# A change to a kernel

A Trainium2 kernel in raw Bass. Each change is traced through the code before it is run; then its result is given, and at the end why.

## The inputs

From the reference program:

~~~python
D_MODEL = 1024
BATCH = 1
SEQ = 256
DEPTH = 2
N_MIXERS = 2
N_A_LAYERS = (DEPTH + 1) // 2
N_B_LAYERS = DEPTH // 2
N_HEADS = 16
HEAD_DIM = 64
N_KV_HEADS = 4
GROUP = N_HEADS // N_KV_HEADS
IDX_HEADS = 8
IDX_DIM = 64
TOPK_MAX = 256
Q_BLOCK = 128
Q_W = N_HEADS * HEAD_DIM
KV_W = N_KV_HEADS * HEAD_DIM
IQ_W = IDX_HEADS * IDX_DIM
DSA_WIDTHS = (Q_W, KV_W, KV_W, IQ_W, IDX_DIM, IDX_HEADS)
DSA_IN = sum(DSA_WIDTHS)
DSA_SPLITS = tuple(int(s) for s in np.cumsum(DSA_WIDTHS)[:-1])
RWKV_HEAD = 64
RWKV_HEADS = D_MODEL // RWKV_HEAD
DECAY_LORA = 64
AAA_LORA = 64
GATE_LORA = 160
GN_EPS = 64e-5
D_FF = 2816
N_MOD = 9
RMS_EPS = 1e-6
kernel_name = "hybrid_dsa_rwkv7_macaron_adaln"
~~~

The reference program's inputs, by name, type and shape:

~~~text
x: float32 [1, 256, 1024]
c: float32 [1, 1024]
ada_w: float32 [2, 1024, 9216]
ada_b: float32 [2, 9216]
ffn_w_gu: float32 [2, 2, 1024, 5632]
ffn_w_down: float32 [2, 2, 2816, 1024]
dsa_w_in: float32 [1, 1024, 2120]
dsa_q_norm: float32 [1, 64]
dsa_k_norm: float32 [1, 64]
dsa_ik_norm: float32 [1, 64]
dsa_w_out: float32 [1, 1024, 1024]
rwkv_mu: float32 [1, 6, 1024]
rwkv_w_rkv: float32 [1, 3, 1024, 1024]
rwkv_w0: float32 [1, 1024]
rwkv_w1: float32 [1, 1024, 64]
rwkv_w2: float32 [1, 64, 1024]
rwkv_a0: float32 [1, 1024]
rwkv_a1: float32 [1, 1024, 64]
rwkv_a2: float32 [1, 64, 1024]
rwkv_g1: float32 [1, 1024, 160]
rwkv_g2: float32 [1, 160, 1024]
rwkv_k_k: float32 [1, 1024]
rwkv_k_a: float32 [1, 1024]
rwkv_r_k: float32 [1, 16, 64]
rwkv_ln_w: float32 [1, 1024]
rwkv_ln_b: float32 [1, 1024]
rwkv_w_out: float32 [1, 1024, 1024]
~~~

## The kernel

This version passes the check below. Parts that the changes do not touch are left out, as marked.

~~~python
import itertools
from contextlib import ExitStack
import concourse.bass as bass
from concourse import mybir
P = 128
F32 = mybir.dt.float32
F32R = mybir.dt.float32r
BF16 = mybir.dt.bfloat16
ALU = mybir.AluOpType
ACT = mybir.ActivationFunctionType
AX = mybir.AxisListType
RMS_EPS = 1e-6
def trunk(nc, a, out):
    SEQ, D = a["x"].shape[1:]
    TT = SEQ // P
    KD = D // P
    FF = a["ffn_w_down"].shape[2]
    FB = 256
    NB = FF // FB
    HD = 64
    QH = a["dsa_w_out"].shape[1] // HD
    KVH = 4
# ... lines 23 to 25 left out
    CH = 32
    NC = SEQ // CH
    RH = a["rwkv_r_k"].shape[1]
    WA, GL = a["rwkv_w1"].shape[2], a["rwkv_g1"].shape[2]
# ... lines 30 to 34 left out
    HALF = 512
# ... lines 36 to 40 left out
    ADA_FRONT = 4
# ... lines 42 to 48 left out
    with ctx:
# ... lines 50 to 52 left out
        def sem(name):
            return ctx.enter_context(nc.semaphore(name))
        top = {"at": -(-nc.sbuf_base // 64) * 64}
        def place(name, shape, dt=F32, at=None):
            size = 1
            for n in shape[1:]:
                size *= n
            size *= 2 if dt == BF16 else 4
            start = top["at"] if at is None else at
            t = nc.alloc_sbuf_tensor_at(name, shape, dt, offset=start)
            if at is None:
                top["at"] = -(-(start + size) // 32) * 32
            return t
# ... lines 66 to 71 left out
        mods = place("mods", [P, HV, HALF])
        h = place("h", [P, TT, D])
# ... lines 74 to 80 stand in the diff
        stat = place("stat", [P, 16])
        masks = place("masks", [P, 2, P])
        chunk_masks = place("chunk_masks", [P, 2, CH])
# ... lines 84 to 86 left out
        chunk_decay = place("chunk_decay", [P, KD, NC])
# ... lines 88 to 90 left out
        dn_at = top["at"]
# ... lines 92 to 97 left out
        hid = place("hid", [P, TT, FB])
# ... lines 99 to 101 left out
        xn = place("xn", [P, 2, HALF])
# ... lines 103 to 119 left out
        r0 = mods_at
        K1 = 1024
        gu_at = gu_hi_at
        gl_at = gu_hi_at + 32 * K1
        raw2_at = raw_at + 16 * K1
# ... lines 125 to 131 left out
        mix_w = place("mix_w", [P, KD, SEQ], at=gu_at + 24 * K1)
        mix_a = place("mix_a", [P, KD, SEQ], at=gl_at + 24 * K1)
        mix_g = place("mix_g", [P, KD, SEQ], at=r0)
# ... lines 135 to 142 stand in the diff
        keep = place("keep", [P, KD * SEQ], at=dn_at + 48 * K1)
        cum = place("cum", [P, KD, SEQ], at=r0 + 8 * K1)
# ... lines 145 to 151 stand in the diff
        v_tok = place("v_tok", [P, TT, D], at=r0)
        r_tok = place("r_tok", [P, TT, HALF], at=dn_at + 28 * K1)
        inv = place("inv", [P, TT, RH, CH], at=dn_at + 8 * K1)
        Aak = place("ak", [P, TT, RH, CH], at=dn_at + 12 * K1)
        inv_in = place("inv_in", [P, CH, CH], at=dn_at + 16 * K1)
        inv_out = place("inv_out", [P, CH, CH], at=dn_at + 20 * K1)
        inv_tmp = place("inv_tmp", [P, CH * CH], at=dn_at + 24 * K1)
# ... lines 159 to 170 stand in the diff
        gn_sq = place("gn_sq", [P, D], at=dn_at + 20 * K1)
        S_part = place("S_part", [P, KD, HD], at=dn_at + 24 * K1)
        S = [place("S_0", [P, KD, HD], at=r0 + 16 * K1), place("S_1", [P, KD, HD], at=r0 + 18 * K1)]
# ... lines 174 to 185 left out
        probs = [place("probs_0", [P, 4, SEQ], at=r0), place("probs_1", [P, 4, SEQ], at=r0 + 4 * K1),
                 place("probs_2", [P, 4, SEQ], at=xT_at + 12 * K1)]
# ... lines 188 to 191 left out
        bank = [ctx.enter_context(nc.psum_tensor(f"bank{i}", [P, HALF], F32)) for i in range(8)]
        acc = [[bank[0], bank[1]], [bank[2], bank[3]]]
        G = [bank[4], bank[5]]
        TB = [bank[6], bank[7]]
        consts = sem("consts")
# ... lines 197 to 266 left out
        wa_hid_ready = sem("wa_hid_ready")
# ... lines 268 to 272 left out
        rk_ready = sem("rk_ready")
        bonus_ready = sem("bonus_ready")
        bonus_out = sem("bonus_out")
        tok_out = sem("tok_out")
# ... lines 277 to 285 left out
        wt_ready = sem("wt_ready")
        wt_out = sem("wt_out")
        u_mm = sem("u_mm")
        u_ready = sem("u_ready")
        s_mm = sem("s_mm")
        s_ready = sem("s_ready")
        ys_ready = sem("ys_ready")
        g_out = sem("g_out")
        pairs_mm = sem("pairs_mm")
        pairs_out = sem("pairs_out")
        turned = sem("turned")
# ... lines 297 to 301 left out
        proj_out = sem("proj_out")
# ... lines 303 to 308 left out
        m_hi = sem("m_hi")
# ... lines 310 to 315 stand in the diff
        ffn_gu = a["ffn_w_gu"].rearrange("l j (k p) (g c) -> l j p k g c", p=P, g=2)
# ... lines 317 to 319 left out
        DSA_IN = [(2048, DSA_SMALL, lambda t: z_small[:, t, :]), (3 * HALF, HALF, lambda t: z[:, t, 3 * HALF:4 * HALF]),
# ... lines 321 to 323 left out
        GROUPS = [(2, "ik", None, 0), (0, "iq", 0, 0), (1, "iq", 1, 0), (0, "q", 0, 0), (1, "q", 1, 0), (7, "k", 0, 0),
# ... lines 325 to 354 left out
            return x.rearrange("p (j e c) -> p j e c", e=2, c=HD)[:, :, e, :]
# ... lines 356 to 364 stand in the diff
            return x.rearrange("p (j o e c) -> p j o e c", o=2, e=2, c=HD)[:, :, o, e, :]
        def dram_block(i, t, c):
            rows = slice((4 * t + c) * RH, (4 * t + c + 1) * RH)
# ... lines 368 to 372 left out
        def _(sp):
            x = a["x"].rearrange("b (t p) d -> p (b t) d", p=P)
            sp.dma_start(ccol[:], a["c"].rearrange("b (k p) -> p (b k)", p=P)).then_inc(c_in, 16)
            sp.wait_ge(consts, 1)
# ... lines 377 to 472 left out
            def ffn(f):
# ... lines 474 to 493 left out
                    sp.wait_ge(d_done[1], f * NB)
# ... lines 495 to 500 stand in the diff
                sp.wait_ge(ada_step, (36 - ADA_FRONT) * KD)
                sp.wait_ge(d_done[1], 3 * NB)
                for name, dst in (("rwkv_w1", w1), ("rwkv_a1", a1)):
                    sp.dma_start(dst[:], a[name][0].rearrange("(k p) n -> p k n", p=P)).then_inc(lora1_in, 16)
# ... lines 505 to 509 left out
                sp.dma_start(kk_row[:], a["rwkv_k_k"].broadcast_to([P, D])).then_inc(ln_in, 16)
# ... lines 511 to 519 left out
                sp.wait_ge(mix_split, 6)
# ... lines 521 to 526 stand in the diff
                for c in range(4):
# ... lines 528 to 533 stand in the diff
            ffn(1)
# ... lines 535 to 544 left out
        @block.gpsimd
# ... lines 546 to 556 stand in the diff
                    pool.wait_ge(made, counts[t])
# ... lines 558 to 585 left out
        def _(pe):
# ... lines 587 to 597 left out
            def front_total(j):
                pe.wait_ge(front_step, sum(KD - n for n in ON_PE[:j + 1]))
                nc.tensor.matmul(TB[j % 2][:], ones[:], front_acc[j % 2], start=False, stop=True).then_inc(ada_sum, 1)
            def ffn_total(f, b):
# ... lines 602 to 604 left out
                nc.tensor.matmul(TB[0][:], ones_r[:], acc_lo[:], start=False, stop=True).then_inc(ada_sum, 1)
            def turn_x(q, parts=range(4)):
                for i in parts:
# ... lines 608 to 614 stand in the diff
                nc.tensor.matmul(out_ap, sta_hi, mov_lo, start=False, stop=False, skip_group_check=True)
                return nc.tensor.matmul(out_ap, sta_lo, mov_hi, start=False, stop=stop, skip_group_check=True)
            def turn_tile(q, t):
# ... lines 618 to 624 stand in the diff
                for k in ks:
# ... lines 626 to 631 left out
                if ks[-1] == KD - 1:
                    mm.then_inc(g_ready[half if g is None else g], 1)
# ... lines 634 to 663 left out
            def turn_hidden(ub, half, first=False):
                pe.wait_ge(hid_ready[half], ub + 1)
# ... lines 666 to 672 stand in the diff
                if half == 0:
# ... lines 674 to 746 left out
            def dsa(q):
# ... lines 748 to 755 left out
                def turn_group(g):
# ... lines 757 to 765 left out
                    else:
                        block = IQ if what == "iq" else (Q1 if first else Q0)
                        pe.wait_ge(z_out[t], block + 1)
                        c0 = 3 * HALF if what == "iq" else 0
                        tiles = [z[:, t, c0 + (first + j) * P:c0 + (first + j + 1) * P] for j in range(4)]
# ... lines 771 to 777 stand in the diff
                    keys = (t + 1) * P
# ... lines 779 to 781 left out
                    for j in range(len(even)):
                        for b, hh in ((be, even[j]), (bo, odd[j])):
                            rows = slice(hh % 2 * HD, hh % 2 * HD + HD)
# ... lines 785 to 800 left out
                def turn_probs(j):
                    for e in range(2):
                        pe.wait_ge(probs_ready, 4 * j + 2 * e + 2)
                        if j:
                            pe.wait_ge(probsT_ready, 2 * j - 1 + e)
# ... lines 806 to 812 stand in the diff
                    if j >= 2:
# ... lines 814 to 819 left out
                    for e in range(2):
                        nc.tensor.matmul(outs[e][:, P:SEQ], z[:, 1, v0:v0 + HD], probsT[:, j % 2, e, SEQ:SEQ + P],
                                         start=False, stop=True, skip_group_check=True).then_inc(o_ready, 1)
# ... lines 823 to 854 left out
            def rwkv(q):
# ... lines 856 to 896 left out
                def some(stream, n):
                    for _ in range(n):
                        next(stream, None)
                def turn_k(d):
                    into = ((bank[0], bank[1]), (bank[2], bank[3])) if d == 0 else ((TB[0], TB[1]), (bank[2], bank[3]))
                    pe.wait_ge(proj_out, 2 * d + 2)
                    pe.wait_ge(kk_normed, 2 * d + 2)
                    for dst, src in zip(into, (kk_toks[d], k_toks[d])):
# ... lines 905 to 911 stand in the diff
                    pe.wait_ge(ab_ready, d + 1)
                    for j in range(4):
                        for n in range(NC):
                            for e in range(2):
# ... lines 916 to 922 stand in the diff
                def ak():
                    pe.wait_ge(ba_out, 2)
                    pe.wait_ge(kd_ready, 2)
                    for j in range(KD):
                        for n in range(NC):
                            for e in range(2):
# ... lines 929 to 935 stand in the diff
                                yield mm
                def by_chunk(sta, mov, into, es=range(2), first=True):
                    for j in range(KD):
                        for e in es:
                            for cc in range(4):
                                rows = chunk_of(cc)
                                mm = nc.tensor.matmul(into[e][rows, j * HD:(j + 1) * HD], sta(rows, 2 * j + e),
                                                      mov(rows, 2 * j + e), start=first and j == 0, stop=True,
                                                      skip_group_check=True, tile_position=(cc * CH, cc * CH))
                            yield j, e, mm
                def x1(t, into):
                    pe.wait_ge(pairs_out, 2)
                    pe.wait_ge(proj_out, 8)
# ... lines 949 to 952 left out
                def turn_r(d):
                    into = G if d == 0 else bank[2:4]
                    pe.wait_ge(proj_out, 10 + 2 * d)
# ... lines 956 to 962 stand in the diff
                pe.wait_ge(wa_hid_ready, 1)
# ... lines 964 to 967 left out
                pe.wait_ge(wa_hid_ready, 2)
# ... lines 969 to 972 left out
                pe.wait_ge(proj_out, 2)
# ... lines 974 to 982 left out
                pe.wait_ge(wa_hid_ready, 4)
# ... lines 984 to 993 left out
                pe.wait_ge(proj_out, 6)
# ... lines 995 to 997 left out
                x1(0, TB)
# ... lines 999 to 1015 stand in the diff
                project(R_BLOCK + 1, 1, bank[2:4])
# ... lines 1017 to 1019 left out
                turn_tok(4)
# ... lines 1021 to 1041 stand in the diff
                        ds = slice(d * HALF, (d + 1) * HALF)
                        pe.wait_ge(tok_out, 9 + 2 * t + d)
                        for rows, a in ((slice(0, P), 0), (slice(0, GL - P), 1)):
                            for o in range(2):
                                mm = nc.tensor.matmul(by_parity(ring[2 * t + d][:], o), hid_g[rows, a, t, turned_by(o)],
                                                      by_parity(g2[rows, a, ds], o), start=not a and not o, stop=a == 1,
# ... lines 1048 to 1070 stand in the diff
                pe.wait_ge(rk_ready, 1)
                for t in range(TT):
# ... lines 1073 to 1081 left out
                def wt(t, into):
                    for j in range(KD):
                        for cc, dst in into:
                            rows = chunk_of(cc)
                            for e in range(2):
                                hh = 2 * j + e
                                mm = nc.tensor.matmul(dst[half_of(e), j * CH:(j + 1) * CH], a_tok[rows, t, hs(hh)],
                                                      inv[rows, t, hh, :], start=True, stop=True,
                                                      tile_position=(cc * CH, e * HD))
                            if j == KD - 1:
                                mm.then_inc(wt_ready, 1)
                u0(0)
                pe.wait_ge(pairs_out, 6)
                pe.wait_ge(bonus_out, 1)
                wt(0, list(enumerate(bank[2:4] + TB)))
# ... lines 1097 to 1140 stand in the diff
            pe.wait_ge(consts, 6)
            pe.wait_ge(c_ready, 3)
# ... lines 1143 to 1152 left out
        def _(act):
            def round_acc(v):
                act.wait_ge(ada_step, (v - ADA_FRONT) * KD + KD)
                nc.scalar.copy(acc_hi[:], ada_acc[:]).then_inc(acc_hi_ready, 1)
# ... lines 1157 to 1328 left out
            def rwkv(q):
# ... lines 1330 to 1341 left out
                def round_mix(m, halves=range(2)):
                    for half in halves:
# ... lines 1344 to 1350 left out
                        nc.scalar.copy(xT_hi[:, ks, :], mixes[m][:, ks, :]).then_inc(mix_hi_ready, 1)
                def projected(n, banks, dst):
                    for t in range(TT):
                        act.wait_ge(g_ready[t], n + 1)
                        nc.scalar.copy(dst(t), banks[t][:]).then_inc(proj_out, 1)
                def values_out(n, banks, d):
                    for t in range(TT):
# ... lines 1358 to 1372 stand in the diff
                        nc.scalar.activation(dst[:, m, :], bank[m // 2][:, m % 2 * SEQ:(m % 2 + 1) * SEQ],
# ... lines 1374 to 1442 left out
                x1_to_U(0, TB)
# ... lines 1444 to 1454 stand in the diff
                projected(R_BLOCK + 1, bank[2:4], lambda t: r_tok[:, t, :])
# ... lines 1456 to 1459 left out
                for t in range(TT):
                    for d in range(2):
                        act.wait_ge(g_ready_rwkv, 2 * t + d + 1)
                        nc.scalar.copy(g_tok[:, t, d * HALF:(d + 1) * HALF], ring[2 * t + d][:]).then_inc(g_out, 1)
# ... lines 1464 to 1466 left out
                nc.scalar.copy(rstat[:, 0:2 * RH], TB[0][:, 0:2 * RH]).then_inc(bonus_out, 1)
# ... lines 1468 to 1472 left out
                def m_out(i, src):
                    t, d = divmod(i, 2)
                    act.wait_ge(turned, 24 + i + 1)
# ... lines 1476 to 1485 left out
                u0s = [bank[0:2], TB]
                for c in range(NC):
# ... lines 1488 to 1496 stand in the diff
                            wt_out_of(at, src)
                    if c == 3:
                        round_block(RWKV_OUT0 + 1, 0, free=True, halves=range(0, 1))
                    elif c == 4:
                        act.wait_ge(ys_ready, 1)
# ... lines 1502 to 1602 left out
        def _(dve):
            count = {"step": 0, "root": 0}
            def chain(ins):
                count["step"] += 1
                ins.then_inc(dve_step, 1)
                dve.wait_ge(dve_step, count["step"])
# ... lines 1609 to 1741 left out
            def rwkv(q):
# ... lines 1743 to 1755 left out
                def mix_in(i, dst, each=False):
                    for k in range(KD):
                        ins = nc.vector.scalar_tensor_tensor(out=dst[:, k, :], in0=xxT[:, k, :], scalar=mu[:, i, k:k + 1],
                                                             in1=uT[:, k, :], op0=ALU.mult, op1=ALU.add)
                        if each or k == KD - 1:
                            ins.then_inc(mix_ready, 1)
                def rest_of_mix(m, halves=range(2)):
                    for half in halves:
                        ks = slice(4 * half, 4 * half + 4)
# ... lines 1765 to 1767 left out
                def part_of(x, d, t):
# ... lines 1769 to 1774 stand in the diff
                        nc.vector.tensor_tensor(kk_toks[d][:, t, :], k_toks[d][:, t, :], kk_row[:, d * HALF:(d + 1) * HALF],
# ... lines 1776 to 1785 left out
                def ab(d):
                    for t in range(TT):
                        src = (bank[t], TB[t])[d]
# ... lines 1789 to 1800 stand in the diff
                def ba_masked(d):
                    for e in range(2):
                        src = (bank[e], TB[e])[d]
                        dve.wait_ge(ba_ready, 2 * d + e + 1)
                        for t in range(TT):
                            dst = inv[:, t, :, :].rearrange("p (d j e) c -> p d j e c", d=2, e=2)[:, d, :, e, :]
                            ins = nc.vector.tensor_tensor(dst, src[:, t * P:(t + 1) * P].rearrange("p (j c) -> p j c", c=CH),
                                                          mask_of(0, 4), ALU.mult)
                        ins.then_inc(ba_out, 1)
                def ak_masked():
                    for e in range(2):
                        dve.wait_ge(pairs_mm, e + 1)
                        dst = Aak[:].rearrange("p t (j e) c -> p (t j) e c", e=2)[:, :, e, :]
                        nc.vector.tensor_tensor(dst, bank[e][:].rearrange("p (j c) -> p j c", c=CH), mask_of(0, 16), ALU.mult
                                                ).then_inc(pairs_out, 1)
                def rp_masked(t):
# ... lines 1817 to 1826 stand in the diff
                        src = (G, bank[2:4])[d][t]
                        dve.wait_ge(turned, 8 + 6 * d + t + 1)
                        ins = nc.vector.tensor_tensor(part_of(rT, d, t), four(src), part_of(decay_in, d, t), ALU.mult)
                    ins.then_inc(r_ready, 1)
# ... lines 1831 to 1835 left out
                for e in range(2):
# ... lines 1837 to 1843 stand in the diff
                nc.vector.tensor_tensor_scan(cum[:].rearrange("p k c -> p (k c)"), keep[:],
                                             sigT[:].rearrange("p k c -> p (k c)"), 0.0, ALU.mult, ALU.add
# ... lines 1846 to 1852 left out
                dve.wait_ge(ln_in, 16)
# ... lines 1854 to 1866 stand in the diff
                    ins = nc.vector.tensor_scalar(gain[:, k, :], aT[:, k, :], cols[:, 3, k:k + 1], cols[:, 5, k:k + 1],
                                                  ALU.mult, ALU.add)
# ... lines 1869 to 1893 left out
                for s_ in range(CH - 2, -1, -1):
# ... lines 1895 to 1901 left out
                    else:
                        ins.then_inc(inv_made, 1)
# ... lines 1904 to 1915 left out
                    elif n == 25:
# ... lines 1917 to 1923 stand in the diff
                    return rstat[:, n + t * RH:n + (t + 1) * RH]
# ... lines 1925 to 1965 left out
                def rest_quarter(i, k0):
# ... lines 1967 to 1973 left out
                    if k0:
                        ins.then_inc(split[i], 1)
# ... lines 1976 to 1982 left out
                for c in range(NC):
# ... lines 1984 to 1992 stand in the diff
                    elif c == 1:
# ... lines 1994 to 2002 left out
                    if c < NC - 1:
                        dve.wait_ge(s_mm, c + 1)
# ... lines 2005 to 2292 left out
~~~

## The check

Each version is built for the chip and then run in the instruction-level simulator with its race detector on. The run must end, and the outputs must be finite and agree with the reference within bounds. A version can fail by a data race, a semaphore race, a deadlock, NaN or inf, wrong values, a read of memory that it has not written, or a refusal by the build. The simulator fills memory that was never written with NaN and refuses most reads of bytes that still belong to an earlier tile. The race detector takes semaphore waits and drains, with what follows from them, as order. Queue order serves between TensorE's matmuls and transposes, except in the row-tile case below; on another engine it does not order a compute instruction's write after an earlier compute instruction's read, whatever the distance. It also counts as data races, when nothing orders them, two engines on one PSUM bank and 32-partition quadrant, reads included; two matmuls from different row tiles of one tiling mode into one bank and quadrant; and two Pool instructions in which different Q7 cores both read or both write the same 16 partitions, the cores being counted from each operand's start partition. A wait on an engine's compute instruction covers its earlier compute instructions. Most reads of SBUF or PSUM bytes last written under another tensor's name are refused, padding included.

## Change 1, to the kernel above

~~~diff
--- before.py
+++ after.py
@@ -74,7 +74,7 @@
         xT_at = top["at"]
         xT_hi = place("xT_hi", [P, KD, SEQ], F32R)
         xT_lo = place("xT_lo", [P, KD, SEQ], F32R)
-        ident = place("ident", [P, P + 64])
+        ident = place("ident", [P, P + 2 * CH])
         ones = place("ones", [P, P])
         ccol = place("ccol", [P, KD])
         cact = place("cact", [P, KD])
@@ -135,8 +135,8 @@
         mix_v = place("mix_v", [P, KD, SEQ], at=gu_at + 24 * K1)
         mix_r = place("mix_r", [P, KD, SEQ], at=gl_at + 24 * K1)
         mixes = [mix_k, mix_v, mix_r]
-        hid_wa = place("hid_wa", [P, TT, P + HD], at=r0 + 16 * K1)
-        hid_g = place("hid_g", [P, 2, TT, P + HD], at=r0 + 16 * K1)
+        hid_wa = place("hid_wa", [P, TT, P + CH], at=r0 + 16 * K1)
+        hid_g = place("hid_g", [P, 2, TT, P + CH], at=r0 + 16 * K1)
         kk_junk = place("kk_junk", [P, 8, HD], BF16, at=r0 + 19 * K1)
         sigT = place("sigT", [P, KD, SEQ], at=dn_at + 32 * K1)
         aT = place("aT", [P, KD, SEQ], at=dn_at + 40 * K1)
@@ -145,7 +145,7 @@
         decay_in = place("decay_in", [P, KD, SEQ], at=dn_at + 48 * K1)
         gain = place("gain", [P, KD, SEQ], at=dn_at)
         decay_before, negT = sigT, sigT
-        bT, kdT, rT = aT, gain, decay_in
+        rT = decay_in
         k_toks = [place("k_tok_0", [P, TT, HALF], at=dn_at + 20 * K1), place("k_tok_1", [P, TT, HALF], at=r0)]
         kk_toks = [place("kk_tok_0", [P, TT, HALF], at=dn_at + 24 * K1), place("kk_tok_1", [P, TT, HALF], at=r0 + 4 * K1)]
         kk_row = place("kk_row", [P, D], at=dn_at + 28 * K1)
@@ -159,12 +159,13 @@
         U = place("U", [P, TT, D], at=raw2_at)
         g2 = place("g2", [P, 2, D], at=gl_at + 24 * K1)
         a_tok = place("a_tok", [P, TT, D], at=gu_at)
-        b_tok = place("b_tok", [P, TT, D], at=dn_at + 32 * K1)
-        kd_tok = place("kd_tok", [P, TT, D], at=xT_at)
-        rp = [place("rp_0", [P, RH, 2, CH], at=dn_at + 28 * K1), place("rp_1", [P, RH, 2, CH], at=dn_at + 12 * K1)]
+        kd_b = [place("kd_b_0", [P, 4, NC, 2, CH], at=r0 + 8 * K1), place("kd_b_1", [P, 4, NC, 2, CH], at=gu_at + 24 * K1)]
+        kdb_tok = place("kdb_tok", [P, 2 * TT, D], at=xT_at)
+        vU = [place("vU_0", [P, 2, D], at=dn_at + 32 * K1), place("vU_1", [P, 2, D], at=raw2_at)]
+        rp = [place("rp_0", [P, 2, RH, CH], at=dn_at + 28 * K1), place("rp_1", [P, 2, RH, CH], at=dn_at + 12 * K1)]
         rk = place("rk", [P, KD, SEQ], at=gl_at)
-        g_tok = place("g_tok", [P, TT, D], at=r0 + 8 * K1)
-        WT = place("WT", [P, KD, SEQ], at=dn_at + 40 * K1)
+        g_tok = place("g_tok", [P, TT, D], at=dn_at + 40 * K1)
+        WT = place("WT", [P, KD, SEQ], at=r0 + 8 * K1)
         ln = place("ln", [P, 2, D], at=dn_at + 16 * K1)
         late = place("late", [P, TT, D], at=dn_at)
         y_tok = [place("y_tok_0", [P, D], at=dn_at + 8 * K1), place("y_tok_1", [P, D], at=dn_at + 16 * K1)]
@@ -310,6 +311,7 @@
         m_split = sem("m_split")
         ln_in = sem("ln_in")
         zeroed = sem("zeroed")
+        v_placed = [sem("v_placed_0"), sem("v_placed_1")]
         masks_made = sem("masks_made")
         gn_step = sem("gn_step")
         m_ready = [m_ready_0, m_ready_1]
@@ -356,9 +358,12 @@
         def chunk_rows(c):
             return slice(c * CH, (c + 1) * CH)
         def place_of(j, cc):
-            return (cc + 2 * (j % 2)) % 4
+            return (cc - j % 2) % 4
         def turned_by(j):
-            return slice(j % 2 * HD, j % 2 * HD + P)
+            return slice(j % 2 * CH, j % 2 * CH + P)
+        def ident_turned(j, back=False):
+            c0 = CH + (-1 if back else 1) * (j % 2) * CH
+            return ident[:, c0:c0 + P]
         def by_parity(x, o):
             return x.rearrange("p (j o c) -> p j o c", o=2, c=P)[:, :, o, :]
         def by_head_pair(x, e, o):
@@ -495,6 +500,10 @@
                 sp.dma_start(last_raw[:], ffn_dn[layer, j, :, 2 * NB - 2:2 * NB, :]).then_inc(last_in, 16)
             def rwkv(q):
                 w_r, w_k, w_v = (a["rwkv_w_rkv"][0, i] for i in range(3))
+                def values_placed(t):
+                    for at in range(4):
+                        r0 = at % 2 * HD
+                        sp.dma_start(vU[t][r0:r0 + CH, at // 2, :], v_tok[chunk_rows(at), t, :]).then_inc(v_placed[t], 16)
                 load_projection(K_BLOCK, w_k, 1)
                 slot_free(3 * (NB - 1), 2, False)
                 sp.dma_start(g1[:], a["rwkv_g1"][0].rearrange("(k p) n -> p k n", p=P)).then_inc(lora1_in, 16)
@@ -521,6 +530,9 @@
                 sp.dma_start(g2[:, 0, :], a["rwkv_g2"][0, 0:P, :]).then_inc(lora1_in, 16)
                 sp.dma_start(g2[0:GL - P, 1, :], a["rwkv_g2"][0, P:GL, :]).then_inc(lora1_in, 16)
                 load_projection(RWKV_OUT0, a["rwkv_w_out"][0], 0)
+                sp.wait_ge(proj_out, 8)
+                sp.wait_ge(turned, 14)
+                values_placed(0)
                 sp.wait_ge(inv_made, 1)
                 sp.dma_start(inv_dram[1], inv_out[:].rearrange("p s u -> p (s u)")).then_inc(inv_stored, 16)
                 sp.wait_ge(inv_stored, 16)
@@ -528,6 +540,8 @@
                     sp.dma_start(sbuf_block(0, c), dram_block(1, 0, c)).then_inc(inv_back[0], 16)
                 for i, name in enumerate(("rwkv_ln_w", "rwkv_ln_b")):
                     sp.dma_start(ln[:, i, :], a[name].broadcast_to([P, D])).then_inc(ln_in, 16)
+                sp.wait_ge(wt_ready, 5)
+                values_placed(1)
                 load_projection(RWKV_OUT0, a["rwkv_w_out"][0], 1)
             ffn(0)
             dsa()
@@ -546,11 +560,11 @@
         def _(pool):
             nc.gpsimd.memset(front_bias[:], 0.0).then_inc(consts, 1)
             nc.gpsimd.memset(stat[:, 8:9], RMS_EPS).then_inc(consts, 1)
-            nc.gpsimd.memset(ident[:, 0:P], 0.0).then_inc(consts, 1)
+            nc.gpsimd.memset(ident[:, CH:CH + P], 0.0).then_inc(consts, 1)
             nc.gpsimd.memset(ones[:], 1.0).then_inc(consts, 1)
             nc.gpsimd.memset(ada_bias[:], 0.0).then_inc(consts, 1)
             pool.wait_ge(consts, 5)
-            nc.gpsimd.affine_select(out=ident[:, 0:P], in_=ident[:, 0:P], compare_op=ALU.not_equal, fill=1.0, base=0,
+            nc.gpsimd.affine_select(out=ident[:, CH:CH + P], in_=ident[:, CH:CH + P], compare_op=ALU.not_equal, fill=1.0, base=0,
                                     pattern=[[-1, P]], channel_multiplier=1).then_inc(consts, 1)
             def causal(made, counts, buf, fill, masked):
                 for t in range(TT):
@@ -608,7 +622,7 @@
                     pe.wait_ge(xn_ready, 4 * q + i + 1)
                     for k in range(4):
                         mm = nc.tensor.transpose(bank[4 + i][:, k * P:(k + 1) * P], xn[:, i % 2, k * P:(k + 1) * P],
-                                                 ident[:, 0:P])
+                                                 ident[:, CH:CH + P])
                     mm.then_inc(xn_turned, 1)
             def products(out_ap, sta_hi, sta_lo, mov_hi, mov_lo, start, stop):
                 nc.tensor.matmul(out_ap, sta_hi, mov_hi, start=start, stop=False, skip_group_check=True)
@@ -618,7 +632,7 @@
                 for d in range(2):
                     pe.wait_ge(xn_ready, 4 * q + 2 * t + d + 1)
                     for k in range(4):
-                        mm = nc.tensor.transpose(bank[2 * t + d][:, k * P:(k + 1) * P], xn[:, d, k * P:(k + 1) * P], ident[:, 0:P])
+                        mm = nc.tensor.transpose(bank[2 * t + d][:, k * P:(k + 1) * P], xn[:, d, k * P:(k + 1) * P], ident[:, CH:CH + P])
                     mm.then_inc(xn_turned, 1)
             def gate_up(n, par, half, width=HALF, ks=range(KD), g=None, split_k=None):
                 tok = slice(half * P, (half + 1) * P)
@@ -666,7 +680,7 @@
                 if not first:
                     pe.wait_ge(hT_ready[half], ub)
                 for t in range(2):
-                    mm = nc.tensor.transpose(TB[half][:, t * P:(t + 1) * P], hid[:, half, t * P:(t + 1) * P], ident[:, 0:P])
+                    mm = nc.tensor.transpose(TB[half][:, t * P:(t + 1) * P], hid[:, half, t * P:(t + 1) * P], ident[:, CH:CH + P])
                 mm.then_inc(t_ready[half], 1)
             def down_last(f, half):
                 pe.wait_ge(hT_ready[half], f * NB + NB)
@@ -771,7 +785,7 @@
                         if what == "q":
                             pe.wait_ge(relu_ready, {0: 3, 1: 4, 2: 6, 3: 5}[b])
                     for j, tile in enumerate(tiles):
-                        mm = nc.tensor.transpose(bank[b][:, j * P:(j + 1) * P], tile, ident[:, 0:P])
+                        mm = nc.tensor.transpose(bank[b][:, j * P:(j + 1) * P], tile, ident[:, CH:CH + P])
                     mm.then_inc(group_turned, 1)
                 def score_pair(i):
                     (be, t, even), (bo, _, odd) = SCORES[i], SCORES[i + 1]
@@ -806,7 +820,7 @@
                         for t in range(TT):
                             for k in range(t + 1):
                                 mm = nc.tensor.transpose(bank[4 + e][:, (t + k) * P:(t + k + 1) * P],
-                                                         probs[j % 3][:, 2 * e + t, k * P:(k + 1) * P], ident[:, 0:P])
+                                                         probs[j % 3][:, 2 * e + t, k * P:(k + 1) * P], ident[:, CH:CH + P])
                         mm.then_inc(probs_turned, 1)
                 def attend(j):
                     pe.wait_ge(probsT_ready, 2 * j + 2)
@@ -905,7 +919,7 @@
                         for t in range(TT):
                             for j in range(4):
                                 mm = nc.tensor.transpose(dst[t][:, j * P:(j + 1) * P], src[:, t, j * P:(j + 1) * P],
-                                                         ident[:, turned_by(j)])
+                                                         ident_turned(j))
                             mm.then_inc(turned, 1)
                 def ba(d):
                     into = (bank[0], bank[1]) if d == 0 else TB
@@ -916,7 +930,7 @@
                                 part = (half_of(e), 4 * d + j, chunk_of(n))
                                 t, cc = divmod(n, 4)
                                 mm = nc.tensor.matmul(into[e][chunk_of(cc), (4 * t + j) * CH:(4 * t + j + 1) * CH],
-                                                      bT[part], negT[part], start=True, stop=True,
+                                                      kd_b[d][half_of(e), j, n, 1, :], negT[part], start=True, stop=True,
                                                       tile_position=(e * HD, cc * CH))
                                 if j == 3 and n == NC - 1:
                                     mm.then_inc(ba_ready, 1)
@@ -929,7 +943,8 @@
                                 part = (half_of(e), j, chunk_of(n))
                                 t, cc = divmod(n, 4)
                                 mm = nc.tensor.matmul(bank[e][chunk_of(cc), (8 * t + j) * CH:(8 * t + j + 1) * CH],
-                                                      kdT[part], negT[part], start=True, stop=True,
+                                                      kd_b[j // 4][half_of(e), j % 4, n, 0, :], negT[part],
+                                                      start=True, stop=True,
                                                       tile_position=(e * HD, cc * CH))
                                 if j == KD - 1 and n == NC - 1:
                                     mm.then_inc(pairs_mm, 1)
@@ -956,7 +971,7 @@
                     for t in range(TT):
                         for j in range(4):
                             mm = nc.tensor.transpose(into[t][:, j * P:(j + 1) * P], r_tok[:, t, j * P:(j + 1) * P],
-                                                     ident[:, turned_by(j)])
+                                                     ident_turned(j))
                         mm.then_inc(turned, 1)
                 lora_in(0)
                 pe.wait_ge(lora2_in, 2 * 16)
@@ -999,17 +1014,21 @@
                 project(R_BLOCK + 1, 0, bank[2:4])
                 x1(1, bank[0:2])
                 turn_r(0)
-                srcs = [negT, kdT, bT]
                 ring = TB + bank[0:2]
+                two_of = lambda r: slice(r * HD, (r + 1) * HD)
                 def turn_tok(i):
-                    what, t, d = i // 4, i // 2 % 2, i % 2
+                    t, d = i // 2 % 2, i % 2
                     if i >= 4:
                         pe.wait_ge(tok_out, i - 3)
                     else:
                         pe.wait_ge(x1_out, i + 1)
                     for j in range(4):
-                        mm = nc.tensor.transpose(ring[i % 4][:, j * P:(j + 1) * P],
-                                                 srcs[what][:, 4 * d + j, t * P:(t + 1) * P], ident[:, 0:P])
+                        if i < 4:
+                            src = negT[:, 4 * d + j, t * P:(t + 1) * P]
+                        else:
+                            n0 = (i - 4) // 2 * 2
+                            src = kd_b[d][:, j, n0:n0 + 2].rearrange("p n w c -> p (n w c)")
+                        mm = nc.tensor.transpose(ring[i % 4][:, j * P:(j + 1) * P], src, ident[:, CH:CH + P])
                     mm.then_inc(turned, 1)
                 turn_tok(0)
                 turn_tok(1)
@@ -1021,21 +1040,21 @@
                 turn_tok(5)
                 def pairs(t, into):
                     for j in range(KD):
-                        for cc in range(4):
-                            for i, sta in enumerate((bT, kdT)):
-                                for e in range(2):
-                                    part = (half_of(e), j, chunk_of(4 * t + cc))
-                                    mm = nc.tensor.matmul(into[e][chunk_of(cc), (2 * j + i) * CH:(2 * j + i + 1) * CH],
-                                                          sta[part], rT[part], start=True, stop=True,
-                                                          tile_position=(e * HD, cc * CH))
-                                    if j == KD - 1 and cc == 3 and i:
-                                        mm.then_inc(pairs_mm, 1)
-                                    yield mm
+                        for at in range(4):
+                            for e in range(2):
+                                n0 = (at // 2 * KD + j) * CH
+                                both = kd_b[j // 4][half_of(e), j % 4, 4 * t + at].rearrange("p w c -> p (w c)")
+                                mm = nc.tensor.matmul(into[e][two_of(at % 2), n0:n0 + CH], both,
+                                                      rT[half_of(e), j, chunk_of(4 * t + at)], start=True, stop=True,
+                                                      tile_position=(e * HD, at % 2 * HD))
+                                if j == KD - 1 and at == 3:
+                                    mm.then_inc(pairs_mm, 1)
+                                yield mm
                 pe.wait_ge(r_ready, 2)
                 pairs_stream = itertools.chain(pairs(0, G), pairs(1, bank[2:4]))
                 for i in range(6, 12):
                     turn_tok(i)
-                    some(pairs_stream, 16)
+                    some(pairs_stream, 8)
                 pe.wait_ge(lora1_in, 5 * 16)
                 for t in range(TT):
                     for d in range(2):
@@ -1048,23 +1067,29 @@
                                                       skip_group_check=True)
                             if a:
                                 mm.then_inc(g_ready_rwkv, 1)
-                            some(pairs_stream, 20)
+                            some(pairs_stream, 10)
                 in_turn = [(e, 2 * jj + (a + e) % 2) for a in range(2) for jj in range(KD // 2) for e in range(2)]
-                def state_update(c, sta, values, first):
+                def state_update(c):
                     t, cc = divmod(c, 4)
                     for e, j in in_turn:
-                        at = place_of(j, cc)
+                        a, r = divmod(place_of(j, cc), 2)
                         c0 = j // 2 * HD
                         mm = nc.tensor.matmul(bank[2 + j % 2][e * HD:(e + 1) * HD, c0:c0 + HD],
-                                              sta[chunk_of(at), t, hs(2 * j + e)], values[chunk_of(at), t, hs(2 * j + e)],
-                                              start=first and j < 2, stop=not first, skip_group_check=True,
-                                              tile_position=(at * CH, e * HD))
-                    return mm
-                def outputs(t, what, values, into, es=range(2), first=False):
-                    for _, _, mm in by_chunk(lambda rows, hh: rp[t][rows, hh, what, :],
-                                             lambda rows, hh: values[rows, t, hs(hh)], into, es, first):
-                        pass
-                    return mm
+                                              kdb_tok[two_of(r), 2 * t + a, hs(2 * j + e)],
+                                              vU[t][two_of(r), a, hs(2 * j + e)],
+                                              start=j < 2, stop=True, skip_group_check=True,
+                                              tile_position=(r * HD, e * HD))
+                    mm.then_inc(s_mm, 1)
+                def outputs(t):
+                    for j in range(KD):
+                        for e in range(2):
+                            for at in range(4):
+                                a, r = divmod(at, 2)
+                                mm = nc.tensor.matmul(ys[t][e][chunk_of(at), j * HD:(j + 1) * HD],
+                                                      rp[t][two_of(r), a, 2 * j + e, :], vU[t][two_of(r), a, hs(2 * j + e)],
+                                                      start=False, stop=True, skip_group_check=True,
+                                                      tile_position=(r * HD, at * CH))
+                    mm.then_inc(ys_ready, 1)
                 ys = [G, [bank[1], bank[0]]]
                 u0s = [bank[0:2], TB]
                 pe.wait_ge(g_out, 4)
@@ -1097,44 +1122,45 @@
                 pe.wait_ge(wt_out, 4)
                 u0(1)
                 wt(1, list(enumerate(bank[2:4] + G)))
+                begun = set()
                 for c in range(NC):
                     t, cc = divmod(c, 4)
                     def with_state(into, sta, done=None):
                         for i, (e, j) in enumerate(in_turn):
                             at = place_of(j, cc)
+                            first = done is None and (t, e, at) not in begun
+                            if first:
+                                begun.add((t, e, at))
                             mm = nc.tensor.matmul(into[e][chunk_of(at), j * HD:(j + 1) * HD],
                                                   sta[half_of(e), j, chunk_of(4 * t + at)], S[c % 2][half_of(e), j, :],
-                                                  start=False, stop=True, skip_group_check=True,
+                                                  start=first, stop=True, skip_group_check=True,
                                                   tile_position=(e * HD, at * CH))
                             if done is not None and i >= RH - 2:
                                 mm.then_inc(done, 1)
                     if c:
                         pe.wait_ge(s_ready, c)
                         with_state(u0s[t], WT, u_mm)
-                    if c == 0:
-                        pe.wait_ge(wt_out, 6)
-                    if c < NC - 1:
-                        state_update(c, kd_tok, v_tok, True)
-                    pe.wait_ge(u_ready, 2 * c + 2)
-                    if c < NC - 1:
-                        state_update(c, b_tok, U, False).then_inc(s_mm, 1)
+                    if c == 1:
+                        pe.wait_ge(wt_out, 8)
                     if c:
                         with_state(ys[t], rT)
                     if c == 0:
-                        pe.wait_ge(wt_out, 8)
-                        outputs(0, 1, v_tok, ys[0], first=True)
-                    elif c == 3:
-                        outputs(1, 1, v_tok, ys[1], first=True)
-                    elif c == 4:
-                        outputs(0, 0, U, ys[0]).then_inc(ys_ready, 1)
-                outputs(1, 0, U, ys[1]).then_inc(ys_ready, 1)
+                        pe.wait_ge(wt_out, 6)
+                    if cc == 0:
+                        pe.wait_ge(v_placed[t], 4 * 16)
+                    pe.wait_ge(u_ready, 2 * c + 2)
+                    if c < NC - 1:
+                        state_update(c)
+                    if c == 4:
+                        outputs(0)
+                outputs(1)
                 def turn_y(t, into):
                     for d in range(2):
                         pe.wait_ge(m_ready[t], d + 1)
                         for k in range(4):
                             mm = nc.tensor.transpose(into[d][:, k * P:(k + 1) * P],
                                                      y_tok[t][:, (4 * d + k) * P:(4 * d + k + 1) * P],
-                                                     ident[:, turned_by(k)])
+                                                     ident_turned(k, True))
                         mm.then_inc(turned, 1)
                 turn_y(0, G)
                 mixer_out(q, RWKV_OUT0, 1, m_split, lambda: turn_y(1, bank[1:3]))
@@ -1358,15 +1384,15 @@
                         dst = v_tok[:, t, d * HALF:(d + 1) * HALF]
                         act.wait_ge(g_ready[t], n + 1)
                         nc.scalar.copy(by_parity(dst, 0), by_parity(banks[t][:], 0))
-                        for g in range(2):
-                            to, src = slice(g * HD, (g + 1) * HD), slice((1 - g) * HD, (2 - g) * HD)
-                            ins = nc.scalar.copy(by_parity(dst, 1)[to], by_parity(banks[t][:], 1)[src])
+                        for at in range(4):
+                            ins = nc.scalar.copy(by_parity(dst, 1)[chunk_rows(at)],
+                                                 by_parity(banks[t][:], 1)[chunk_rows((at + 1) % 4)])
                         ins.then_inc(proj_out, 1)
                 def lora_hidden(i, dst, src, fn):
                     act.wait_ge(lora_ready, i + 1)
                     by_tile = src.rearrange("p (t c) -> p t c", t=TT)
                     nc.scalar.activation(dst[:, :, 0:P], by_tile, fn)
-                    nc.scalar.activation(dst[:, :, P:P + HD], by_tile[:, :, 0:HD], fn).then_inc(wa_hid_ready, 1)
+                    nc.scalar.activation(dst[:, :, P:P + CH], by_tile[:, :, 0:CH], fn).then_inc(wa_hid_ready, 1)
                 def lora_sigmoid(e, dst):
                     for m in range(KD):
                         act.wait_ge(wa_ready, 4 * e + m // 2 + 1)
@@ -1444,11 +1470,11 @@
                 round_half(R_BLOCK + 1, 1)
                 x1_to_U(1, bank[0:2])
                 ring = TB + bank[0:2]
-                dsts = [a_tok, kd_tok, b_tok]
                 def tok(i, after):
-                    what, t, d = i // 4, i // 2 % 2, i % 2
+                    t, d = i // 2 % 2, i % 2
+                    dst = a_tok[:, t] if i < 4 else kdb_tok[:, (i - 4) // 2]
                     act.wait_ge(turned, after + i + 1)
-                    nc.scalar.copy(dsts[what][:, t, d * HALF:(d + 1) * HALF], ring[i % 4][:]).then_inc(tok_out, 1)
+                    nc.scalar.copy(dst[:, d * HALF:(d + 1) * HALF], ring[i % 4][:]).then_inc(tok_out, 1)
                 act.wait_ge(turned, 10)
                 tok(0, 10)
                 tok(1, 10)
@@ -1488,9 +1514,10 @@
                     t, cc = divmod(c, 4)
                     act.wait_ge(u_mm, 2 * c + 2)
                     for o in range(2):
-                        rows = chunk_rows(place_of(o, cc))
-                        ins = nc.scalar.copy(by_head_pair(U[rows, t, :], 1, o),
-                                             u0s[t][1][rows, :].rearrange("p (j o c) -> p j o c", o=2, c=HD)[:, :, o, :])
+                        at = place_of(o, cc)
+                        a0 = at % 2 * HD + CH
+                        ins = nc.scalar.copy(by_head_pair(vU[t][a0:a0 + CH, at // 2, :], 1, o),
+                                             u0s[t][1][chunk_rows(at), :].rearrange("p (j o c) -> p j o c", o=2, c=HD)[:, :, o, :])
                     ins.then_inc(u_ready, 1)
                     if c == 0:
                         for at, src in enumerate(bank[2:4] + TB + bank[2:4] + G):
@@ -1769,6 +1796,8 @@
                     return x[:, 4 * d:4 * d + 4, t * P:(t + 1) * P]
                 def four(b):
                     return b[:].rearrange("p (k c) -> p k c", k=4)
+                def chunks(x):
+                    return x.rearrange("p k (n c) -> p k n c", c=CH)
                 def kk_scaled(d):
                     for t in range(TT):
                         dve.wait_ge(proj_out, 2 * d + t + 1)
@@ -1789,12 +1818,14 @@
                         dve.wait_ge(turned, 4 * d + t + 1)
                         nc.vector.scalar_tensor_tensor(out=part_of(negT, d, t), in0=four(src), scalar=-1.0,
                                                        in1=part_of(decay_before, d, t), op0=ALU.mult, op1=ALU.mult)
-                        ins = nc.vector.tensor_tensor(part_of(bT, d, t), four(src), part_of(aT, d, t), ALU.mult)
+                        ins = nc.vector.tensor_tensor(kd_b[d][:, :, 4 * t:4 * t + 4, 1, :], chunks(four(src)), chunks(part_of(aT, d, t)),
+                                                      ALU.mult)
                     ins.then_inc(ab_ready, 1)
                 def kd(d):
                     for t in range(TT):
                         dve.wait_ge(turned, 4 * d + t + 3)
-                        ins = nc.vector.tensor_tensor(part_of(kdT, d, t), four(bank[2 + t]), part_of(gain, d, t), ALU.mult)
+                        ins = nc.vector.tensor_tensor(kd_b[d][:, :, 4 * t:4 * t + 4, 0, :], chunks(four(bank[2 + t])),
+                                                      chunks(part_of(gain, d, t)), ALU.mult)
                     ins.then_inc(kd_ready, 1)
                 def mask_of(i, n):
                     return chunk_masks[:, i:i + 1, :].broadcast_to([P, n, CH])
@@ -1817,10 +1848,8 @@
                     for e in range(2):
                         src = (G, bank[2:4])[t][e]
                         dve.wait_ge(pairs_mm, 2 + 2 * t + e + 1)
-                        dst = rp[t][:].rearrange("p (j e) a c -> p j e (a c)", e=2)[:, :, e, :]
-                        mask = chunk_masks[:, 1:2, :].unsqueeze(1).broadcast_to([P, 8, 2, CH])
-                        nc.vector.tensor_tensor(dst.rearrange("p j (a c) -> p j a c", a=2),
-                                                src[:].rearrange("p (j a c) -> p j a c", a=2, c=CH), mask, ALU.mult
+                        dst = rp[t][:].rearrange("p a (j e) c -> p (a j) e c", e=2)[:, :, e, :]
+                        nc.vector.tensor_tensor(dst, src[:].rearrange("p (j c) -> p j c", c=CH), mask_of(1, 16), ALU.mult
                                                 ).then_inc(pairs_out, 1)
                 def r_scaled(d):
                     for t in range(TT):
@@ -1837,7 +1866,8 @@
                     rows = slice(e * HD, (e + 1) * HD)
                     nc.vector.tensor_copy(rk_heads[rows, :, e], cols[rows, 4, :]).then_inc(zeroed, 1)
                 chain(nc.vector.tensor_scalar(cols[:, 5, :], cols[:, 3, :], -1.0, 1.0, ALU.mult, ALU.add))
-                chain(nc.vector.tensor_copy(ident[:, P:P + HD], ident[:, 0:HD]))
+                chain(nc.vector.tensor_copy(ident[:, 0:CH], ident[:, P:P + CH]))
+                chain(nc.vector.tensor_copy(ident[:, P + CH:P + 2 * CH], ident[:, CH:2 * CH]))
                 rest_half(K_BLOCK + 1, 0)
                 dve.wait_ge(wa_out, KD)
                 dve.wait_ge(zeroed, 5)
@@ -1854,13 +1884,12 @@
                 kk_scaled(0)
                 mix_in(0, mix_r)
                 dve.wait_ge(decay_out, 1)
-                ends = lambda o: decay_in[:].rearrange("p (k o) (t g u c) -> p k o t g u c", o=2, t=TT, g=2, u=2
-                                                       )[:, :, o, :, :, :, CH - 1]
-                into = lambda o: chunk_decay[:].rearrange("p (k o) (t g u) -> p k o t g u", o=2, t=TT, g=2)[:, :, o]
+                ends = lambda o: decay_in[:].rearrange("p (k o) (n c) -> p k o n c", o=2, c=CH)[:, :, o, :, CH - 1]
+                into = lambda o: chunk_decay[:].rearrange("p (k o) n -> p k o n", o=2)[:, :, o]
+                nc.vector.tensor_copy(into(0), ends(0))
                 for t in range(TT):
-                    nc.vector.tensor_copy(into(0)[:, :, t], ends(0)[:, :, t])
-                    for g in range(2):
-                        nc.vector.tensor_copy(into(1)[:, :, t, g], ends(1)[:, :, t, 1 - g])
+                    nc.vector.tensor_copy(into(1)[:, :, 4 * t + 1:4 * t + 4], ends(1)[:, :, 4 * t:4 * t + 3])
+                    nc.vector.tensor_copy(into(1)[:, :, 4 * t:4 * t + 1], ends(1)[:, :, 4 * t + 3:4 * t + 4])
                 dve.wait_ge(wa_out, 2 * KD)
                 dve.wait_ge(mix_ready, KD + 5)
                 for k in range(KD):
@@ -1917,7 +1946,10 @@
                         r_scaled(1)
                 dve.wait_ge(r_ready, 2)
                 rp_masked(0)
-                nc.vector.tensor_tensor(rk[:], rT[:], kdT[:], ALU.mult).then_inc(rk_ready, 1)
+                for d in range(2):
+                    ks = slice(4 * d, 4 * d + 4)
+                    ins = nc.vector.tensor_tensor(chunks(rk[:, ks, :]), chunks(rT[:, ks, :]), kd_b[d][:, :, :, 0, :], ALU.mult)
+                ins.then_inc(rk_ready, 1)
                 rp_masked(1)
                 rest_of_block(RWKV_OUT0, 1, halves=range(0, 1))
                 def rstat_of(n, t):
@@ -1984,9 +2016,10 @@
                     t, cc = divmod(c, 4)
                     dve.wait_ge(u_mm, 2 * c + 1)
                     for o in range(2):
-                        rows = chunk_rows(place_of(o, cc))
-                        ins = nc.vector.tensor_copy(by_head_pair(U[rows, t, :], 0, o),
-                                                    u0s[t][0][rows, :].rearrange("p (j o c) -> p j o c", o=2, c=HD)[:, :, o, :])
+                        at = place_of(o, cc)
+                        a0 = at % 2 * HD + CH
+                        ins = nc.vector.tensor_copy(by_head_pair(vU[t][a0:a0 + CH, at // 2, :], 0, o),
+                                             u0s[t][0][chunk_rows(at), :].rearrange("p (j o c) -> p j o c", o=2, c=HD)[:, :, o, :])
                     ins.then_inc(u_ready, 1)
                     if c == 0:
                         late_shift(0)
~~~

### Trace

1. The diff in its own order:
- `ident` grows to P + 64 in another spelling, with the identity moved to columns 32..159.
- `hid_wa` and `hid_g` lose 32 columns per block.
- `bT` and `kdT` give way to `kd_b`: 8 KiB each, at r0+8K and gu_at+24K.
- `b_tok` and `kd_tok` become `kdb_tok`. `vU` is new at dn_at+32K and raw2_at. `rp` is relaid, and `g_tok` and `WT` swap places.
- `v_placed` semaphores are added, and the rotation becomes one chunk instead of two.
- SP gains `values_placed(0)` and `values_placed(1)`.
- Pool and the PE transposes take the new `ident` slice.
- `ba`, `ak` and `turn_tok` read `kd_b`. `state_update` and `outputs` become 64-row matmuls, and each matmul of `pairs` now writes 64 output rows. The recurrence loop is reordered and gets `begun`.
- ACT changes `values_out`, `lora_hidden`, `tok` and the U copies.
- DVE changes `ab`, `kd`, `rp_masked`, the identity tails, `chunk_decay`, `rk` and the U copies.

2. Rotation. Columns 0:32 copy 128:160, which are identity columns 96..127. Columns 160:192 copy 32:64, identity columns 0..31. For odd j, `ident_turned` starts at column 64 and gives tokens 32..127, 0..31, so place p holds chunk p+1. `place_of(1, cc)` = (cc-1)%4 agrees, and so do `values_out` with (at+1)%4 and `turned_by`. The `back` slice starts at 0 and sends place q-1 to q. Consistent. The two tail copies go through `chain`.

3. `chunk_decay` for odd j: entries 4t+1..4t+3 take ends 4t..4t+2, and entry 4t takes 4t+3. That is the same rotation. Shapes [P,4,3] and [P,4,1] match.

4. `kd_b` rows after transposing. For i=4,5, n0=0 and the destination is `kdb_tok[:, 0]`; for i=6,7, n0=2 and it is index 1; for i=10,11, n0=6 and it is index 3. Rows are kd 32, b 32, kd 32, b 32. `vU` puts v at rows at%2*64 and U at +32, block at//2. `state_update` divides `at` the same way, so the contraction of 64 rows pairs kd with v and b with U. Each slice read has been written for that parity.

5. Is `vU_0` written over live `negT` (both at dn_at+32K)? The `turned` counts are 8 after `turn_k`, 10 after `turn_r(0)`, and 11..14 for `turn_tok(0..3)`; `r_scaled(1)` waits for 15 and 16. SP waits `turned, 14`, so the last `negT` transpose is complete. `proj_out, 8` covers the writes of `v_tok`. Closed.

6. `vU_1` lies on `U`. SP waits `wt_ready, 5`. `wt(0)` gives four increments, and the fifth is in `wt(1)`, queued after `u0(1)`. The reads of `U` are finished. PE waits `v_placed[t], 64` at c=0 and c=4, with four DMAs each: 64. Closed. `WT` on `kd_b_0` follows `rk_ready`, the bonus and `wt`.

7. Does `kd_b` overwrite `cum` or `mix_v` too early? The DVE lines that place those last reads against `ab(0)` and `ab(1)` are left out. Nothing is concluded.

8. `pairs`: stationary [64, 64], output rows 64*(at%2), column (at//2*8+j)*32, maximum 480+32 = 512. Tile (e*64, (at%2)*64), with e choosing the bank, so the two row tiles do not share a bank. The `rp_masked` pattern merges (a j): stride 1024 = 16*64. The mask repeats by 32 rows. Good.

9. `begun`: at c=1 the places are 1 (even j) and 0 (odd j), and the first matmul in each quadrant clears its bits. At c=3 the places are 3 and 2. In tile 0 the chunk-0 columns of even j in quadrant 0 and odd j in quadrant 3 stay clear, so `outputs(0)` overwrites them. The Trainium skill's PSUM page gives that clearing by bank and quadrant. Values come out right.

10. Row tiles in `state_update`: the bank is 2+j%2 and r is fixed for a parity within one c. Across c, `s_mm` to `s_ready` stands between. Closed.

11. Row tiles in `ys`. `with_state(ys[t], rT)` uses `tile_position=(e * HD, at * CH)`, K=64, M=32. The new `outputs` uses `tile_position=(r * HD, at * CH)`, also K=64, M=32: the same 64x32 mode. In the old code `by_chunk` used 32x32 tiles, a different mode. Can bank and quadrant match while the row tile differs? For `ys[1][0]` = bank[1], e=0 puts `with_state` in row tile 0. `outputs` at at=3 has r=1, row tile 64, in the same bank[1] and quadrant 3.

12. Is there an order for tile 0? The last `with_state(ys[0], rT)` is at c=3. `outputs(0)` runs at c=4 after `u_ready, 10`, which follows `u_mm` from c=4's WT matmuls, queued later than c=3's ys matmuls. Ordered.

13. Tile 1 at c=7: `with_state(u0s[1], WT, u_mm)` raises `u_mm` to 16. Then `with_state(ys[1], rT)` issues 16 matmuls without a semaphore. Then `pe.wait_ge(u_ready, 16)`, no state update, and `outputs(1)`. `u_ready` 16 comes from the DVE and ACT copies, which wait only for `u_mm` 15 and 16, raised before the ys matmuls. Nothing in the wait reaches those sixteen.

14. At c=7 cc=3, so even j writes at=3 and odd j at=2. With e=0 and even j, the target is bank[1] quadrant 3 from row tile 0. The fourth matmul of `outputs(1)` (j=0, e=0, at=3) goes there from row tile 64. With e=1 and odd j, bank[0] quadrant 2 gets row tile 64, while `outputs` at at=2 uses row tile 0. The check excludes queue order across row tiles, and the Trainium skill's PSUM page says different row tiles of one mode into one bank and quadrant collide. The pair stays open.

15. Weighing: deadlock is unlikely, since SP's new waits depend only on matmuls ahead of the inverse and on `wt(1)`. Values, shapes and written bytes trace correctly where printed. The hidden reuse of `cum` and `mix_v` is only a possibility. The unordered pair at c=7 exists on every schedule, so the forecast is a data race reported between the last `with_state(ys[1], rT)` and `outputs(1)`.

Verdict before the run: it fails with a data race (chance of passing: 9 in 100).

### Result

The version failed with a data race.

~~~text
PsumBankConflict: PSUM bank conflict (core 0): PE WRITE(bank1) and the earlier PE WRITE(bank1) both use PSUM bank 1, partitions 96-127, and nothing orders them: the earlier instruction is PE instruction #4785 and engine PE is only synchronized with PE instructions through #4778. PSUM collision: two Tensor Engine matmuls from different row tiles (stationary operands at SBUF partitions 0 and 64, tiling mode 64x32) write the same PSUM bank quadrant (partitions 96-127 and 96-127) without ordering. The PE array runs different row tiles of one tiling mode concurrently; on trn2 this is NRT error 1004 (PSUM_COLLISION) at 4 or more fp32 columns per matmul and silently wrong sums at 1-2 columns.
Prior Instruction I-5703 :  PE Matmult out=[dt.float32@bank1_set+49536:[[512, 32], [1, 64]]] in=[dt.float32@S_1_144_set+384:[[512, 64], [1, 64]], dt.float32@decay_in_110_set+1760:[[2048, 64], [1, 32]]] start_tensor_calc=False stop_tensor_calc=True tile_size=(64, 32) tile_position=(0, 96) 
Current Instruction I-5717 :  PE Matmult out=[dt.float32@bank1_set+49152:[[512, 32], [1, 64]]] in=[dt.float32@vU_1_131_set+132096:[[2048, 64], [1, 64]], dt.float32@rp_1_133_set+66048:[[1024, 64], [1, 32]]] start_tensor_calc=False stop_tensor_calc=True tile_size=(64, 32) tile_position=(64, 96) 
~~~

## Trying a fix

Steps 13 and 14 found it: #4785 (I-5703, tile (0, 96)) is the seventh `with_state(ys[1], rT)` matmul at c=7, e=0 and j=6; I-5717 (tile (64, 96)) is j=0, e=0, at=3 of `outputs(1)`. #4778 is the last counted `WT` matmul.

~~~diff
--- before.py
+++ after.py
@@ -292,4 +292,5 @@
         s_ready = sem("s_ready")
         ys_ready = sem("ys_ready")
+        ys_mm = sem("ys_mm")
         g_out = sem("g_out")
         pairs_mm = sem("pairs_mm")
@@ -1144,5 +1145,5 @@
                         pe.wait_ge(wt_out, 8)
                     if c:
-                        with_state(ys[t], rT)
+                        with_state(ys[t], rT, ys_mm if c == NC - 1 else None)
                     if c == 0:
                         pe.wait_ge(wt_out, 6)
@@ -1154,4 +1155,5 @@
                     if c == 4:
                         outputs(0)
+                pe.wait_ge(ys_mm, 2)
                 outputs(1)
                 def turn_y(t, into):
~~~

Only c=7 raises `ys_mm`, on its last two matmuls, and a wait for 2 covers all sixteen before `outputs(1)`. Passing `done` there forces `first` false, but c=4 to c=6 have begun all four places, so no clearing is lost. PE waits only on its own queued work, so no deadlock arises. `outputs(0)` is ordered by `u_ready`. The remaining risk is a fault in the tail that this one hid, in reuse that left-out lines place. Chance of passing: 85 in 100.

The patched version passed the check.

The run confirms that waiting for `ys_mm` 2 removes the reported pair and that nothing hidden behind it fails the check; the patched version was not run on a chip. The patch cures the fault: the last sixteen matmuls complete before `outputs(1)` starts. It gives up only the overlap of those two groups and keeps the whole change. `outputs(0)` needs no such wait, since it is ordered through `u_ready`.

## Why change 1 failed

Queue order does not serve between row tiles of one tiling mode in one bank and quadrant; the check's text says so and the message states the rule. Before the change `by_chunk` used 32-row tiles, another mode than that of `with_state`, so the rule did not apply to these lines. By the PSUM page and the message, 64 columns per matmul expose the pair to error 1004 on a chip if the two overlap in time (not run).

The trace in hindsight. The forecast was right. Steps 13 and 14 decided it, down to bank[1], quadrant 3 and the fourth matmul of `outputs(1)`.

Step 1 is false in "`ident` grows to P + 64": it was already P + 64, so its size is unchanged.

Step 8 is false in "stride 1024 = 16*64": in `rp` the a stride is 16*32 = 512 = 8*64, and the merge of (a j) still holds.

Step 7 rested on left-out lines. The patched version leaves that placement alone, and its pass settles the doubt for the check. Step 6 closed the reads of `U` and the reuse under `WT` partly on left-out lines, and step 15 dismissed deadlock without tracing it; the pass bears out both for the check. Step 15 is also false in that SP's new waits depend "only on matmuls": `proj_out` is raised by ACT copies, and the transposes counted up to `turned` 14 wait for `x1_out`.

To carry over. When a change alters the row tile or tiling mode of matmuls, as widening the contraction does, recompute row tile, tiling mode, bank and quadrant against every other matmul that writes that bank. Where two share mode, bank and quadrant but not the row tile, find an order by completion that covers the last earlier one, the final trip of the loop included.
